# A change to a kernel

A Trainium2 kernel in raw Bass. Each change is traced through the code before it is run; then its result is given, and at the end why.

## The inputs

From the reference program:

~~~python
D_MODEL = 1024
BATCH = 1
SEQ = 256
DEPTH = 1
CTX_LEN = 256
GRID_W = 64
EPS = 1e-6
N_MOD = 6
GDN_HEADS = 8
GDN_HEAD_DIM = 128
GDN_WIDTH = GDN_HEADS * GDN_HEAD_DIM
GDN_CHUNK = 64
CONV_SIZE = 3
GLA_HEADS = 4
GLA_KEY_DIM = D_MODEL // 2
GLA_VALUE_DIM = D_MODEL
GLA_DK = GLA_KEY_DIM // GLA_HEADS
GLA_DV = GLA_VALUE_DIM // GLA_HEADS
GLA_GATE_RANK = 16
GLA_GATE_NORMALIZER = 16.0
GLA_CHUNK = 64
N_EXPERTS = 32
TOP_K = 4
D_EXPERT = D_MODEL
SWIGLU_LIMIT = 7.0
SWIGLU_ALPHA = 1.702
MOE_BLOCK = 128
IN_SPLITS = (GDN_WIDTH, GDN_WIDTH, GDN_WIDTH, GDN_WIDTH, 2 * GDN_HEADS, 2 * GDN_HEADS,
             GLA_KEY_DIM, GLA_KEY_DIM, GLA_VALUE_DIM, GLA_VALUE_DIM, 2 * GLA_GATE_RANK, 2 * D_MODEL)
D_IN = 4 * GDN_WIDTH + 4 * GDN_HEADS + 2 * GLA_KEY_DIM + 2 * GLA_VALUE_DIM + 2 * GLA_GATE_RANK + 2 * D_MODEL
F32 = jnp.float32
_first_inputs = first_inputs
_narrow_inputs = first_inputs
D_MIX = D_MODEL
N_HEADS_A = 8
HEAD_DIM_A = 64
Q_BLOCK = 128
N_HEADS_B = 8
def setup_inputs(seed=0):
    out = dict(first_inputs(seed))
    for name, value in second_inputs(seed + 1).items():
        if name != "x":
            out[name + "_2"] = value
    return out
def setup_inputs(seed=0):
    import zlib
    import numpy as np
    out = dict(_drawn_inputs(seed))
    spreads = {}
    factors = {'q_lat_norm_2': 4.714, 'conv_b_2': 6.953}
    for name, (base, spread) in spreads.items():
        noise = np.random.default_rng([zlib.crc32(name.encode()), seed]).standard_normal(out[name].shape)
        drawn = base * np.exp(spread * noise) if base else spread * noise
        out[name] = __import__('jax').numpy.asarray(drawn.astype(out[name].dtype))
    for name, factor in factors.items():
        out[name] = (out[name] * factor).astype(out[name].dtype)
    return out
~~~

## The kernel

This version passes the check below. Parts that the changes do not touch are left out, as marked.

~~~python
import math
from contextlib import ExitStack
import numpy as np
import concourse.bass as bass
from concourse import mybir
P = 128
D = 1024
KT = D // P
L = 256
NTILE = 2 * L // P
EPS = 1e-6
NMOD = 6
# ... lines 13 to 22 left out
GU_UNITS = KT // 2
# ... lines 24 to 39 left out
class Chain:
    def __init__(self, eng, sem, base=0):
        self.eng, self.sem, self.n = eng, sem, base
    def __call__(self, ins, n=1):
        ins.then_inc(self.sem, n)
        self.n += n
        self.eng.wait_ge(self.sem, self.n)
        return ins
class Scope:
# ... lines 49 to 62 left out
    def sem(self, name):
        self.used.append(self.nc.alloc_semaphore(name=self.stage + name))
        return self.used[-1]
    def sems(self, name, n):
        return [self.sem(f"{name}{i}") for i in range(n)]
# ... lines 68 to 76 left out
class Filler:
    def __init__(self, s, A, S):
        self.A, self.S = A, S
# ... lines 80 to 82 left out
        self.landed, self.stored = s.sems("fill_in", 6), s.sems("fill_stored", 2)
        self.home = [f % 2 + (2 if f in LENT else 4 if f in MOVED else 0) for f in range(FILL)]
        self.done, self.copied = s.sem("fill_done"), s.sem("fill_copied")
    def tokens(self, f):
        return slice(0, 2 * L) if f < NWHOLE else slice(L, 2 * L)
    def buffer(self, f):
        return (self.w, self.lent, self.w2)[self.home[f] // 2][:, f % 2]
    def earlier(self, f):
        return [g for g in range(f) if self.home[g] == self.home[f]]
    def load(self, sp, f):
        if f >= FILL:
            return
        before = self.earlier(f)
        if before:
            sp.wait_ge(self.done, before[-1] + 1)
        sp.dma_start(self.buffer(f), self.A.w_fill[f]).then_inc(self.landed[self.home[f]], 16)
    def ready(self, pe, f):
        pe.wait_ge(self.landed[self.home[f]], 16 * (len(self.earlier(f)) + 1))
# ... lines 101 to 108 left out
    def multiply(self, pe, f, bank):
        self.ready(pe, f)
        for c in range(KT):
            self.step(pe, f, c, bank)
# ... lines 113 to 118 left out
    def keep(self, act, f, bank, dst):
        act.wait_ge(self.done, f + 1)
        act.activation(dst, bank[:, 0:L], ACT.Copy).then_inc(self.copied, 1)
# ... lines 122 to 131 left out
def mix_in_stage(nc, A, C, S):
    NU = NMOD * D // 512
    HEAD = 4
    NPJ = 12
    NQ = 4
    with Scope(nc, "mix_in_") as s:
        wm = s.sb("wm", [P, HEAD - 1, KT, 512])
        ring = s.sb("pj_ring", [P, 2, KT, UNIT])
        ccol = s.sb("ccol", [P, KT, 2])
        ccolp = s.sb("ccolp", [P, KT, 32])
        modrow = s.sb("modrow", [P, 4, 512])
        bcol = s.sb("bcol", [P, NMOD * KT])
        gmix, gffn = s.sb("gmix", [P, KT]), s.sb("gffn", [P, KT])
        sel, selb = s.sb("sel", [P, 2]), s.sb("selb", [P, P])
# ... lines 146 to 161 left out
        junk = S.pq[:].rearrange("p a b -> p (a b)")[:, 0:D]
        pm = [s.ps(f"pm{n}", [P, 512]) for n in range(2)]
        pj = s.ps("pj", [P, 2, 2, 512])
# ... lines 165 to 171 stand in the diff
        s_pw, s_pf, s_pe, s_k = s.sems("pj_in", 2), s.sems("pj_full", 2), s.sems("pj_copied", 2), s.sem("taps")
# ... lines 173 to 182 stand in the diff
                pe.wait_ge(s_free[b], turn)
            return pm[b]
        def see_pm(eng, k):
            b, turn = TURN[k]
            eng.wait_ge(s_full[b], turn + 1)
            return pm[b]
# ... lines 189 to 194 stand in the diff
            return (n + NQ) % NPJ
        def latent(n):
            return unit_at(n) < NQ
        TAPS = [(dr, dc) for dr in (0, -1, 1) for dc in (-1, 0, 1) if (dr, dc) != (0, 0)]
        PER = [16 if latent(n) else 20 for n in range(NPJ)]
        TAPS_DONE = [sum(PER[:n + 1]) for n in range(NPJ)]
        with nc.Block() as block:
            @block.sync
            def _(sp):
                def unit(n):
                    z = n % 2
                    if n >= 2:
# ... lines 207 to 214 stand in the diff
                sp.dma_start(ccol[:], A.ccol).then_inc(s_cc, 16)
                sp.dma_start(xc, A.xall.rearrange("t p d -> p t d")).then_inc(s_x, 16)
                leading(0)
                for dst, src in ((C.const, A.consts), (bcol, A.b_mod_col), (gmix, A.norm_mix_col),
                                 (gffn, A.norm_ffn_col), (sel, A.sel)):
                    sp.dma_start(dst[:], src).then_inc(s_const, 16)
                leading(2)
                unit(0)
                leading(1)
                unit(1)
# ... lines 225 to 227 left out
                sp.dma_start(sm[:], A.scan_masks[0:32, 0:2]).then_inc(s_gi, 16)
                sp.dma_start(gcol[:], A.gate_cols).then_inc(s_gi, 16)
# ... lines 230 to 247 stand in the diff
                    S.fill.load(sp, f)
                sp.wait_ge(s_bs, 7)
                sp.dma_start(A.bias_split.rearrange("n p c -> p n c"), parts[:]).then_inc(s_o, 16)
# ... lines 251 to 262 left out
                sp.wait_ge(s_o, 112)
            @block.scalar
# ... lines 265 to 274 stand in the diff
                        act.wait_ge(s_tr, 2 * ((t + 2) % NTILE) + h + 1)
                        act.activation(S.hT[:, 4 * h:4 * h + 4, t * P:(t + 1) * P],
                                       pj[:, t % 2, h, :].rearrange("p (k n) -> p k n", k=4), ACT.Copy).then_inc(s_xt, 1)
                def project(n):
                    z, c = n % 2, span(n)
                    act.wait_ge(s_pf[z], n // 2 + 1)
                    if n >= 2:
                        act.wait_ge(s_k, TAPS_DONE[n - 2])
                    k = c.stop - c.start
                    for j in range(2):
                        act.activation(raw[:, z, j, 0:k], pj[:, z, j, 0:k], ACT.Copy)
                    for j in range(2):
                        t = 2 * unit_at(n) + j
                        dst = S.pq[:, t, :] if latent(n) else S.pkv[:, t - 8, :]
                        i = act.activation(dst, pj[:, z, j, 0:k], ACT.Copy, scale=cw[:, t, 4:5])
                    i.then_inc(s_pe[z], 1)
                act.wait_ge(s_cc, 16)
                act.wait_ge(s_z, 1)
                act.activation(ccolp[:, :, 0:2], ccol[:], ACT.Silu).then_inc(s_c, 1)
                act.wait_ge(s_x, 16)
                for n, t in enumerate((2, 3, 0, 1)):
# ... lines 296 to 299 left out
                mod_row(0)
                for t in (2, 3, 0, 1):
                    turned(t)
                mod_row(2)
                act.wait_ge(s_xt, 2 * NTILE)
                for half in range(2):
# ... lines 306 to 309 left out
                    if half == 0:
                        mod_row(1)
                        mod_row(3)
# ... lines 313 to 321 stand in the diff
                act.wait_ge(s_sp, 1)
                act.activation(nx[:], small[64:96, :], ACT.Copy).then_inc(s_sx, 1)
# ... lines 324 to 339 stand in the diff
                act.wait_ge(s_v, REST_AT)
# ... lines 341 to 352 stand in the diff
                        x8 = S.pkv[:, c.start + 4 * g:c.start + 4 * g + 4]
                        act.activation(x8, x8, ACT.Silu)
                    if c.start == 0:
                        S.fill.copy(act, 0, small)
                act.wait_ge(s_k, TAPS_DONE[NPJ - 1])
                act.activation(S.pq[:], S.pq[:], ACT.Silu)
                S.fill.copy(act, 1, pc)
            @block.tensor
            def _(pe):
                def mod_unit(n):
                    b = take_pm(pe, f"u{n}")
                    if n < HEAD:
# ... lines 365 to 372 stand in the diff
                            right = first[:, k, :] if n == HEAD - 1 else wm[:, z, k, :]
                            i = pe.matmul(b[32 * q:32 * q + 32, :], ccolp[:, k, :], right, start=(h == 0), stop=(h == 1))
                    i.then_inc(s_full[TURN[f"u{n}"][0]], 1)
                def columns(units, u0):
                    for n in units:
                        copied_pm(pe, f"u{n}")
                        for j in range(4):
# ... lines 380 to 389 stand in the diff
                        if t < 2:
                            pe.wait_ge(s_xt, 2 * t + h + 1)
# ... lines 392 to 404 left out
                def project(n):
                    z = n % 2
                    pe.wait_ge(s_pw[z], 16 * (n // 2 + 1))
                    if n >= 2:
                        pe.wait_ge(s_pe[z], n // 2)
                    project_part(n, range(KT)).then_inc(s_pf[z], 1)
                pe.wait_ge(s_c, 1)
                mod_unit(0)
# ... lines 413 to 415 left out
                mod_unit(2)
                columns([0, 2], 0)
                pe.wait_ge(s_pw[0], 16)
                project_part(0, range(KT // 2))
                mod_unit(1)
                pe.wait_ge(s_pw[1], 16)
                project_part(1, range(KT // 2), (0,))
                mod_unit(3)
                columns([1], 0)
                project_part(1, range(KT // 2), (1,))
# ... lines 426 to 434 stand in the diff
                pe.wait_ge(s_hc, KT)
                for k in range(KT // 2):
                    for h in range(2):
                        kk = k + h * KT // 2
# ... lines 439 to 463 stand in the diff
                    b = take_pm(pe, f"q{n}")
# ... lines 465 to 473 stand in the diff
                g.wait_ge(s_bi, 16)
                for n in range(3):
# ... lines 476 to 480 left out
            def _(v):
                link = Chain(v, s_v)
                done = {"taps": 0}
                def convolve(n):
                    z, image_only = n % 2, latent(n)
                    v.wait_ge(s_pe[z], n // 2 + 1)
                    last = {}
                    for dr, dc in TAPS:
                        for j in range(2):
                            t = 2 * unit_at(n) + j
                            out = S.pq[:, t, :] if image_only else S.pkv[:, t - 8, :]
                            for image in ((True,) if image_only or dr else (True, False)):
                                cols = slice(L, 2 * L) if image else slice(0, L)
                                dst = out if image_only else out[:, cols]
                                xin = raw[:, z, j, 0:L] if image_only else raw[:, z, j, cols]
                                wt = cw[:, t, 3 * (dr + 1) + dc + 1:3 * (dr + 1) + dc + 2]
                                width = GRID_W if image else L
                                nr = L // width
                                o = dst.rearrange("p (r w) -> p r w", w=width)
                                xx = xin.rearrange("p (r w) -> p r w", w=width)
                                r0, r1 = max(0, -dr), min(nr, nr - dr)
                                c0, c1 = max(0, -dc), min(width, width - dc)
                                oo = o[:, r0:r1, c0:c1]
                                if (j, image) in last:
                                    v.wait_ge(s_k, last[j, image])
                                v.scalar_tensor_tensor(oo, xx[:, r0 + dr:r1 + dr, c0 + dc:c1 + dc], wt, oo,
                                                       ALU.mult, ALU.add).then_inc(s_k, 1)
                                done["taps"] += 1
                                last[j, image] = done["taps"]
                    assert done["taps"] == TAPS_DONE[n]
                v.memset(ccolp[:], 0.0).then_inc(s_z, 1)
                v.memset(C.eps[:], EPS)
                v.wait_ge(s_const, 80)
                v.tensor_copy(selb[:], sel[:, 0:1].to_broadcast([P, P])).then_inc(s_sel, 1)
# ... lines 515 to 521 left out
                for half in range(2):
                    ks = slice(4 * half, 4 * half + 4)
                    v.wait_ge(s_col, 2 * half + 1)
                    for kind in range(2):
                        c = slice(KT * kind + ks.start, KT * kind + ks.stop)
                        v.tensor_tensor(mcol[:, c], pc[:, 2 * c.start:2 * c.stop].rearrange("p (k t) -> p k t", t=2),
# ... lines 528 to 532 left out
                    v.wait_ge(s_ab, 4 * half + 4)
                    if half == 0:
                        v.wait_ge(s_xt, 2 * NTILE)
# ... lines 536 to 549 stand in the diff
                link(v.scalar_tensor_tensor(x[:], small[0:32, :], gcol[:, 1:2], nx[:], ALU.add, ALU.add))
                link(v.tensor_scalar(nx[:], x[:], -1.0, None, ALU.mult))
                link(v.tensor_tensor(nx[:], nx[:], x[:], ALU.min))
                v.wait_ge(s_gb, 32)
                gates(4)
                v.wait_ge(s_a, 2)
                link(v.tensor_scalar(w[:], u[:], 1.0, None, ALU.add))
                convolve(3)
                link(v.tensor_tensor(S.lr[:], S.lr[:], small[32:64, :], ALU.add))
# ... lines 559 to 584 left out
                convolve(4)
                convolve(5)
                v.wait_ge(s_a, 6)
                for d, e in enumerate((u, w)):
# ... lines 589 to 602 stand in the diff
                    for d in range(2):
                        if n == 0:
                            v.tensor_copy(S.tokq[:, d, :, 0, :], col[:, :, 40 * d:40 * d + HA])
                            i = v.tensor_copy(S.tokq[:, d, :, 2, :], col[:, :, 64 + 40 * d:64 + 40 * d + HA])
# ... lines 607 to 614 stand in the diff
QUANT_AT = REST_AT + 2
def delta_scan_stage(nc, A, C, S):
    DK = float(P) ** -0.5
# ... lines 618 to 632 left out
    USES = []
    USES += [("v", t, g) for t in range(NTILE) for g in g2]
    USES += [("kn", h) for h in range(HA)]
    USES += [("qn", b) for b in range(HA // 2)]
    for t in range(NTILE):
        USES += [(kind, t, g) for kind in (("kg", "qg") if t >= 2 else ("kg",)) for g in g2]
    USES += [("k", t, g) for t in range(NTILE) for g in g2]
    for kind in ("y5", "d5"):
        USES += [(kind, d, c) for d in d2 for c in range(2)]
    USES += [("e5", d, c) for c in range(2) for d in d2]
    for kind in ("y6", "d6"):
        USES += [(kind, d, t) for t in range(NTILE) for d in d2]
    for n in range(NTILE):
        for kind in (("ks",) if n else ()) + ("vn",):
            USES += [(kind, n, d, g) for d, g in BATCH]
        for d, g in BATCH:
            USES += [("o", n, d, g)] if n >= 2 else []
            USES += [("kv", n, d, g)] if n < NTILE - 1 else []
    RING = 6
    TURN = {u: (i % RING, i // RING) for i, u in enumerate(USES)}
    assert len(TURN) == len(USES)
    with Scope(nc, "delta_scan_") as s:
# ... lines 655 to 665 left out
        S.fill.lent = st[:].rearrange("p a h n -> p (a h n)").rearrange("p (z k n) -> p z k n", z=2, k=KT)
# ... lines 667 to 682 left out
        full, free = s.sems("bank_full", RING), s.sems("bank_free", RING)
        F0, F1 = FILL_AT["delta_scan"]
        s_in, s_row = s.sem("tables_in"), s.sems("rows_in", 2)
        s_sqk, s_sqq = s.sem("k_squared"), s.sem("q_squared")
        s_ln, s_rtk, s_rtq, s_nk, s_nq = (s.sem(n) for n in ("logs", "k_roots", "q_roots", "k_normed", "q_normed"))
        s_mk, s_dm = s.sems("mask_added", 2), s.sems("decay_done", 2)
        s_x0, s_z = s.sem("x_start"), s.sem("tl_zeroed")
        s_bs, s_bl, s_sub, s_xs = s.sems("m_stored", 2), s.sem("m_in"), s.sems("column", 2), s.sems("x_stored", 2)
        s_x1, s_x2, s_x3 = s.sems("x_first_in", 2), s.sems("x_second_in", 2), s.sems("x_rest_in", 2)
        s_qr, s_qe, s_qg, s_eg, s_s = s.sems("q_rows_in", 2), s.sems("q_decay", 2), s.sems("qg_done", 2), s.sem("end_decay"), s.sem("state_done")
        def flat(b):
            return bank[b][:].rearrange("p h n -> p (h n)")
        def take(eng, u):
            b, turn = TURN[u]
            if turn:
                eng.wait_ge(free[b], turn)
            return bank[b]
        def see(eng, u):
            b, turn = TURN[u]
            eng.wait_ge(full[b], turn + 1)
            return bank[b]
        def copied(eng, u):
            b, turn = TURN[u]
            eng.wait_ge(free[b], turn + 1)
# ... lines 707 to 711 left out
        def store_m(eng, d):
            for g in g2:
                copied(eng, ("kg", NTILE - 1, g))
            for b in range(NB):
                eng.dma_start(A.block_m[d].rearrange("(a b) (j i) -> b j a i", b=NB, j=BLK)[b],
                              tt[d][:].rearrange("p t h n -> p (t h) n")[quad(b), :, quad(b)]).then_inc(s_bs[d], 16)
        def load_m(eng, d):
            eng.wait_ge(s_bs[d], 16 * NB)
            eng.dma_start(bm[d].rearrange("p j i -> p (j i)"), A.block_m[d]).then_inc(s_bl, 16)
        def store_blocks(eng, d):
            eng.wait_ge(s_sub[d], NSUB + 1)
            eng.dma_start(A.block_t[d], xt[d].rearrange("p i c -> p (i c)")).then_inc(s_xs[d], 16)
            eng.wait_ge(s_sub[d], NSUB + 2)
            eng.dma_start(A.block_tt[d], xx[d].rearrange("p c i -> p (c i)")).then_inc(s_xs[d], 16)
        def low(eng, d, b, sem):
            eng.dma_start(tl[d][:].rearrange("p t h n -> p (t h) n")[quad(b), :, LC[d, b]:LC[d, b] + BLK],
                          A.block_t[d].rearrange("(a b) (i c) -> b i a c", b=NB, i=BLK)[b]).then_inc(sem, 16)
        def diagonal(eng, d, b, sem):
            eng.dma_start(tt[d][:].rearrange("p t h n -> p (t h) n")[quad(b), :, quad(b)],
                          A.block_tt[d].rearrange("(a b) (c i) -> b c a i", b=NB, c=BLK)[b]).then_inc(sem, 16)
        with nc.Block() as block:
# ... lines 733 to 778 left out
            def _(act):
# ... lines 780 to 843 left out
                for n in range(NTILE):
                    for i, (d, g) in enumerate(BATCH):
# ... lines 846 to 881 left out
            def _(v):
# ... lines 883 to 963 left out
                for n in range(NTILE):
                    if n:
                        for i, (d, g) in enumerate(BATCH):
# ... lines 967 to 972 left out
                    for i, (d, g) in enumerate(BATCH):
# ... lines 974 to 984 left out
                        if n >= 2:
                            b = see(v, ("o", n, d, g))
                            dst = S.oa[:, heads[g], (t - 2) * P:(t - 1) * P]
                            if n == 2:
                                m = v.tensor_copy(dst, b[:])
                            else:
                                copied(v, ("o", 2, 1 - d, g))
                                m = v.tensor_tensor(dst, dst, b[:], ALU.add)
                            m.then_inc(freesem(("o", n, d, g)), 1)
            @block.tensor
            def _(pe):
                fill = lambda f: S.fill.multiply(pe, f, fbank[f % 2])
                def turn(kind, src, t, g):
                    b = take(pe, (kind, t, g))
                    for h in range(HALF):
                        m = pe.transpose(b[:, h, :], src[:, HALF * g + h, t * P:(t + 1) * P], C.ident)
# ... lines 1001 to 1005 left out
                for h in range(HA):
                    pe.wait_ge(s_sqk, h // HALF + 1)
                    take(pe, ("kn", h))
                    pe.matmul(flat(TURN["kn", h][0]), C.ones, sq[:, h, :], start=True, stop=True).then_inc(fullsem(("kn", h)), 1)
                fill(3)
                pe.wait_ge(s_sqq, 1)
                for b in range(HA // 2):
                    take(pe, ("qn", b))
                    pe.matmul(flat(TURN["qn", b][0]), C.ones, sqq[:, 2 * b:2 * b + 2, :].rearrange("p h n -> p (h n)"),
# ... lines 1015 to 1100 left out
                for n in range(NTILE):
                    if n:
                        for i, (d, g) in enumerate(BATCH):
# ... lines 1104 to 1109 left out
                    for i, (d, g) in enumerate(BATCH):
# ... lines 1111 to 1120 left out
                    for i, (d, g) in enumerate(BATCH):
# ... lines 1122 to 1136 left out
def linear_attention_stage(nc, A, C, S):
# ... lines 1138 to 1140 left out
    NH = HB
# ... lines 1142 to 1147 left out
    USES = [("z", d, h) for d in d2 for h in range(NH)]
    USES += [("v", t, u) for t in range(NTILE) for u in range(2)]
    USES += [("k", d, n) for d in d2 for n in range(STEPS)]
    USES += [("kv", n, d, u) for n in range(STEPS) for d in d2 for u in range(2)]
    USES += [("att", d, t, c) for d in d2 for c in range(2) for t in range(2)]
    USES += [("o", t, u) for t in range(2) for u in range(2)]
    RING = 6
    TURN = {u: (i % RING, i // RING) for i, u in enumerate(USES)}
    with Scope(nc, "linear_") as s:
# ... lines 1157 to 1183 left out
        full, free = s.sems("bank_full", RING), s.sems("bank_free", RING)
        s_in, s_tab, s_x = s.sem("gate_w_in"), s.sem("tables_in"), s.sem("projections_in")
        s_z, s_w, s_ln, s_l, s_gt, s_gc, s_rest, s_gl = (s.sems(n, 2) for n in (
            "z_biased", "exp_abs", "softplus", "log_gate", "tile_sums", "chunk_sums", "exponent", "end_decay"))
        s_ex, s_m = s.sems("exped", 2), s.sems("scaled", 2)
        s_zero, s_sum = s.sem("cleared"), s.sem("att_summed")
        def flat(u):
            return bank[TURN[u][0]][:].rearrange("p a n -> p (a n)")
        def take(eng, u):
            b, turn = TURN[u]
            if turn:
                eng.wait_ge(free[b], turn)
            return bank[b]
        def see(eng, u):
            b, turn = TURN[u]
            eng.wait_ge(full[b], turn + 1)
            return bank[b]
        def copied(eng, u):
            b, turn = TURN[u]
            eng.wait_ge(free[b], turn + 1)
# ... lines 1204 to 1207 left out
        with nc.Block() as block:
# ... lines 1209 to 1231 left out
            def _(pe):
                fill = lambda f: fills.multiply(pe, f, fbank[f % 2])
# ... lines 1234 to 1275 left out
                for d in d2:
                    for c, (kk, qq) in enumerate(((ka[d], qa[d]), (kc[d], qc[d]))):
# ... lines 1278 to 1304 left out
            def _(act):
                copy_fill = lambda f: fills.copy(act, f, fbank[f % 2])
                def exp_of(d, e, src, sc):
                    act.activation(ex[d][e % 2], src, ACT.Exp, scale=sc).then_inc(s_ex[d], 1)
# ... lines 1309 to 1371 left out
            def _(v):
                def less(dst, src, at_, n, flip):
                    c = src.rearrange("p h (c n) -> p h c n", n=n)
                    o = dst.rearrange("p h (c n) -> p h c n", n=n)
# ... lines 1376 to 1380 left out
                def scan(dst, src, mask, d):
# ... lines 1382 to 1387 left out
                def times(d, dst, e, x, sc, n):
                    v.wait_ge(s_ex[d], n)
                    v.scalar_tensor_tensor(dst, e, sc, x, ALU.mult, ALU.mult).then_inc(s_m[d], 1)
# ... lines 1391 to 1450 left out
def merge_route_stage(nc, A, C, S):
    with Scope(nc, "merge_") as s:
        block_of = lambda n: S.ring[:, n:n + 4, :].rearrange("p a b -> p (a b)")
        pz = block_of(0).rearrange("p (c n) -> p c n", n=L)
        w, s_w = [block_of(4 + 4 * n).rearrange("p (k n) -> p k n", k=KT) for n in range(2)], s.sems("branch_weights_in", 2)
# ... lines 1456 to 1473 left out
        (s_in, s_pz, s_wo, s_x, s_sq, s_ss, s_v, s_rt, s_sil, s_ya, s_pa, s_t, s_y, s_z, s_xs, s_rs, s_tr, s_h, s_xt, s_xta, s_ln, s_sqb, s_pb) = (
            s.sem(n) for n in ("in", "branch_gates_in", "wo_in", "x_in", "squared", "sums", "chain", "rooted", "silu", "gated",
# ... lines 1476 to 1478 left out
        s_re = s.sem("first_half_rest")
        s_rw, s_tab, s_wa, s_rb, s_br, s_l, s_e, s_p, s_r, s_m = (s.sem(n) for n in (
# ... lines 1481 to 1485 left out
        with nc.Block() as block:
# ... lines 1487 to 1539 left out
            def _(act):
# ... lines 1541 to 1563 left out
                def square(src, c):
                    act.activation(junk[:, 0:src.shape[1]], src, ACT.Square, accum_out=ss[:, c:c + 1]).then_inc(s_xs, 1)
# ... lines 1566 to 1765 left out
def load_expert_unit(sp, A, S, pair, u, z):
    dst = S.unit[z]
    if u < 2 * GU_UNITS:
        e, n = pair * 2 + u // GU_UNITS, u % GU_UNITS
        src = A.w_gu_units[bass.ds(e, 1), n].rearrange("e p n -> (e p) n")
    else:
        src = A.w_down_units[bass.ds(pair, 1), u - 2 * GU_UNITS].rearrange("e p n -> (e p) n")
    sp.dma_start(dst, src).then_inc(S.landed[z], 16)
def expert_programs(A, C, S, s, bank):
# ... lines 1775 to 1791 left out
    landed, unit = S.landed, S.unit
    (s_used, s_sel, s_gx, s_xT, s_selw, s_pt, s_put, s_glu, s_lin, s_sig, s_hid, s_tr, s_trc,
     s_yc, s_sc, s_ac, s_last, s_ended, s_bs, s_bd, s_mid, s_shift, s_xv) = (s.sem(n) for n in (
# ... lines 1795 to 1811 left out
    def sync(sp):
# ... lines 1813 to 1826 left out
        count = sp.value_load(S.count[0:1, 0:1], min_val=0, max_val=L)
# ... lines 1828 to 1853 left out
    def vector(v):
        def picks(e):
# ... lines 1856 to 1859 left out
            m.then_inc(s_sel, 1)
# ... lines 1861 to 1871 left out
        def add(it, q, done=s_ac):
# ... lines 1873 to 1920 left out
    def scalar(act):
# ... lines 1922 to 1927 left out
        def gates(it):
            for j in range(2):
                act.wait_ge(s_glu, it * 2 + (j + 1))
                act.activation(sig, glu, ACT.Sigmoid, scale=ALPHA).then_inc(s_sig, 1)
# ... lines 1932 to 1950 left out
    def tensor(pe):
# ... lines 1952 to 1960 left out
        def arrived(it, n, odd):
            return it * (2 * PER) + (16 * ((PER * odd + n) // RING + 1) - 2 * PER * odd)
        def ups(it, odd):
            pe.wait_ge(s_xT, it + 1)
            pe.wait_ge(s_bs, it + 1)
            for j in range(2):
# ... lines 1967 to 1971 left out
                for k in range(KT):
                    u = j * GU_UNITS + k // 2
                    z, r0 = slot(u, odd), 2 * F * (k % 2)
                    if k % 2 == 0:
                        pe.wait_ge(landed[z], arrived(it, u, odd))
# ... lines 1977 to 1983 left out
        def spread(it, added):
            pe.wait_ge(s_put, it + 1)
            for q in range(4):
                t, h = q // 2, q % 2
                if q < 2:
                    pe.wait_ge(s_yc, it * 2 + (h + 1))
                else:
                    pe.wait_ge(*added(q - 1))
                pe.matmul(yb[h], put[:, t * P:(t + 1) * P], ysb[:, h, :],
                          start=True, stop=True).then_inc(s_sc, 1)
        def added_before(it):
            return lambda n: (s_ac, it * 4 + (4 + n))
        def middle(it, odd, more):
# ... lines 1997 to 2001 left out
            if more:
                pe.wait_ge(s_sel, it + 2)
# ... lines 2004 to 2016 left out
            for n in range(4):
                u = 2 * GU_UNITS + n
                z = slot(u, odd)
                pe.wait_ge(landed[z], arrived(it, u, odd))
# ... lines 2021 to 2029 left out
        def body(p, ask):
            first = p * PAIRS
            pe.wait_ge(s_sel, first + 1)
# ... lines 2033 to 2054 left out
HD = 64
NOPE, ROPE = 64, 32
# ... lines 2057 to 2072 left out
def second_layer_programs(A, C, S, s, bank, out):
    HQ = NOPE + ROPE
# ... lines 2075 to 2119 left out
    pu, py, pt = [bank[n][:].rearrange("p (r a) n -> p r (a n)", r=2) for n in (2, 3)], (0, 1, 6, 7), (4, 5)
    s_w = s.sems("w_in", 3)
    u_in, d_in = s.sems("up_in", 2), s.sems("down_in", 2)
    d_free = s.sems("down_used", 2)
    up, conv, gel, hidden = s.sems("up_done", 2), s.sems("conv_done", 2), s.sems("gelu_done", 2), s.sems("hid_done", 2)
    (s_g2, s_ze, s_x2, s_xr, s_xn, s_t2, s_l2, s_h2, s_k, s_yd, s_zs, s_zr, s_zd, s_out, s_ra) = (s.sem(n) for n in (
        "ffn_gains_in", "zeroed_sums", "x2_done", "x2_roots", "xn2_done", "x2_turned", "hT2_low", "hT2_high", "taps",
        "down_done", "out2_squares", "out2_roots", "out2_done", "stored", "root_chain"))
    (s_gc, s_gf, s_up, s_bias, s_wo, s_z, s_m, s_gg, s_t, s_ha, s_hd, s_p, s_c, s_sq, s_rt, s_n, s_xd, s_rr) = (s.sem(n) for n in (
        "gains_in", "final_gain_in", "up_in", "key_bias_in", "wo_in", "z_done", "scaled", "gains_joined", "z_turned", "hT_low",
        "hT_high", "projected", "copied", "squares", "roots", "norms", "x_done", "scale_done"))
    (s_lt, s_ct, s_u, s_qe, s_v, s_d, s_q, s_zq, s_qa, s_q2, s_qb, s_kb) = (s.sem(n) for n in (
        "latents_turned", "latents_copied", "up_done", "up_copied", "chain", "turned_by_angle", "q_turned", "zeroed",
        "q_copied", "latent_q_turned", "latent_q_copied", "latent_k_copied"))
    (s_s, s_b, s_ng, s_e, s_pt, s_pc, s_o, s_r, s_y, s_ys, s_yr, s_yt, s_tc, s_f, s_po, s_yo, s_os, s_or, s_on) = (
        s.sem(n) for n in (
# ... lines 2136 to 2188 left out
    def tensor(pe):
        def project(v, t):
            c, n = BLOCKS[v]
            g = 2 * v + t
            pe.wait_ge(s_w[v % 3], 16 * (v // 3 + 1))
            if v == 0:
                pe.wait_ge(s_ha, t + 1)
                pe.wait_ge(s_hd, t + 1)
            if g >= 4:
                pe.wait_ge(s_c, g - 3)
            for k in range(KT):
                m = pe.matmul(flat(4 + g % 4)[:, 0:n], hT[:, k, t * P:(t + 1) * P], wi[:, v % 3, k, 0:n],
                              start=(k == 0), stop=(k == KT - 1))
            m.then_inc(s_p, 1)
# ... lines 2203 to 2299 left out
        def multiply(a, t, h, b):
            pe.wait_ge(s_tc, 2 * a + t + 1)
            for k in range(4):
                m = pe.matmul(b[:].rearrange("p a n -> p (a n)"), yT[:, 4 * a + k, t * P:(t + 1) * P],
                              wo[:, 4 * a + k, 512 * h:512 * h + 512], start=(k == 0), stop=(k == 3))
            m.then_inc(s_po, 1)
# ... lines 2306 to 2389 left out
    def scalar(act):
        def square(src, c):
            act.activation(junk[:, 0:src.shape[1]], src, ACT.Square, accum_out=stat[:, c:c + 1]).then_inc(s_sq, 1)
# ... lines 2393 to 2456 left out
        for n, (a, t, c) in enumerate(STEPS):
# ... lines 2458 to 2461 left out
            src = sc[:, n % 2] if a == 0 else pS[n % 3]
# ... lines 2463 to 2484 left out
        def root_of(src, c, ready, n, sem):
            act.wait_ge(*ready)
            act.activation(junk[:], src, ACT.Square, accum_out=stat[:, c:c + 1]).then_inc(s_ys, 1)
            act.wait_ge(s_ys, n)
            act.activation(rstd[:, c:c + 1], stat[:, c:c + 1], ACT.Sqrt, scale=1.0 / D, bias=C.eps[:]).then_inc(sem, 1)
# ... lines 2490 to 2518 left out
    def vector(v):
# ... lines 2520 to 2554 left out
        for t in range(2):
            cos, sin = rope[:, 0, t, :], rope[:, 1, t, :]
            v.wait_ge(s_u, 2 * t + 1)
            for g in range(2):
                src = flat(g)[:, 0:4 * HQ].rearrange("p (h n) -> p h n", n=HQ)
# ... lines 2560 to 2562 left out
            for g in range(2):
                src = flat(2 + g).rearrange("p (h n) -> p h n", n=NOPE + HD)
# ... lines 2565 to 2612 left out
        for n, (a, t, c) in enumerate(STEPS):
# ... lines 2614 to 2616 left out
            if a == 0:
# ... lines 2618 to 2621 left out
                src, neg = sc[:, n % 2], -1.0
            else:
                src, neg = pS[n % 3], -HQ ** -0.5
            v.tensor_reduce(mx[:, n % 2, :], src, AX, ALU.max).then_inc(s_b, 1)
# ... lines 2626 to 2735 left out
def build(nc, A, out):
    with Scope(nc) as s:
        C, S = Bag(), Bag()
        C.const = s.sb("const", [P, 2, P])
        C.ident, C.ones = C.const[:, 0, :], C.const[:, 1, :]
        C.eps = s.sb("eps", [P, 1])
        S.a2, S.b2 = s.sb("a2", [P, KT]), s.sb("b2", [P, KT])
        S.g = s.sb("gates", [P, 2, D])
        S.g1, S.g2 = S.g[:, 0, :], S.g[:, 1, :]
        with Scope(nc) as mix:
# ... lines 2746 to 2760 left out
            S.count = mix.sb("count", [P, 1], I32)
            S.ring, S.landed = mix.sb("expert_ring", [P, 12, 2 * D]), mix.sems("expert_landed", EXPERT_RING)
# ... lines 2763 to 2821 left out
def tables():
# ... lines 2823 to 2839 left out
    count = (abs(q - k) <= 64).astype(np.float64) + ((q - k) % 4 == 0) + ((q - k) % 16 == 0)
# ... lines 2841 to 2875 left out
~~~

## The check

Each version is built for the chip and then run in the instruction-level simulator with its race detector on. The run must end, and the outputs must be finite and agree with the reference within bounds. A version can fail by a data race, a semaphore race, a deadlock, NaN or inf, wrong values, a read of memory that it has not written, or a refusal by the build. The simulator fills memory that was never written with NaN and refuses most reads of bytes that still belong to an earlier tile.

## Change 1, to the kernel above

~~~diff
--- before.py
+++ after.py
@@ -165,7 +165,7 @@
         pc, small = s.ps("pc", [P, 512]), s.ps("small", [P, 512])
         s_cc, s_c, s_z, s_const, s_x, s_gb, s_w, s_w2 = (s.sem("cond_in"), s.sem("cond_silu"), s.sem("cond_zero"), s.sem("tables_in"),
                                                          s.sem("x_in"), s.sem("gate_bias_in"), s.sems("mod_first_in", HEAD),
-                                                         s.sems("mod_later_in", 2))
+                                                         s.sems("mod_later_in", HEAD - 1))
         s_full, s_free = s.sems("pm_full", 2), s.sems("pm_free", 2)
         s_col, s_ss, s_rv, s_rs, s_xn = s.sem("columns"), s.sem("squares"), s.sem("mean_square"), s.sem("rstd"), s.sem("xn")
         s_tr, s_xt, s_ab, s_ht, s_hc = s.sem("x_turned"), s.sem("x_copied"), s.sem("affine"), s.sem("hT_latent"), s.sem("hT_context")
@@ -173,10 +173,11 @@
         s_sw, s_cw, s_gi, s_sp, s_sx = s.sem("small_in"), s.sem("conv_w_in"), s.sem("gate_in"), s.sem("small_done"), s.sem("small_copied")
         s_bi, s_bs = s.sem("bias_in"), s.sem("bias_split")
         s_v, s_a, s_o, s_sel = s.sem("gate_chain"), s.sem("gate_act"), s.sem("rows_out"), s.sem("selected")
-        USES = ["u0", "u2", "u1", "u3", "u4", "u5", "b4", "b5", "u6", "u7", "u8", "u9", "u10", "u11", "b10", "b11", "q0", "q1"]
+        s_md = s.sem("mod_products")
+        USES = ["u0", "u2", "u1", "u3", "b4", "b5", "q0", "q1", "u10", "u11", "b10", "b11"]
         TURN = {k: (i % 2, i // 2) for i, k in enumerate(USES)}
-        COL_READY = {4: 3, 5: 3, 6: 3, 7: 3, 10: 4, 11: 4}
-        SPREAD_READY = {8: "b4", 9: "b5"}
+        VEC = (4, 10)
+        PAIR_DONE = {n: 2 * KT * (n // 2 - 1) for n in range(*VEC)}
         def take_pm(pe, k):
             b, turn = TURN[k]
             if turn:
@@ -189,6 +190,10 @@
         def copied_pm(eng, k):
             b, turn = TURN[k]
             eng.wait_ge(s_free[b], turn + 1)
+        def home(n):
+            return (n - HEAD) % (HEAD - 1)
+        def arrived(eng, n):
+            eng.wait_ge(s_w2[home(n)], 16 * ((n - HEAD) // (HEAD - 1) + 1))
         def span(n):
             return slice(L, 2 * L) if latent(n) else slice(0, 2 * L)
         def unit_at(n):
@@ -207,8 +212,11 @@
                         sp.wait_ge(s_pf[z], n // 2)
                     sp.dma_start(ring[:, z], A.w_in_units[unit_at(n)]).then_inc(s_pw[z], 16)
                 def later(n):
-                    z = n % 2
-                    see_pm(sp, f"u{n - 2 if n >= HEAD + 2 else z}")
+                    z = home(n)
+                    if n < HEAD + 3:
+                        see_pm(sp, f"u{z}")
+                    else:
+                        sp.wait_ge(s_md, PAIR_DONE[n - 3])
                     sp.dma_start(wm[:, z], A.w_mod_units[n]).then_inc(s_w2[z], 16)
                 def leading(n):
                     sp.dma_start(wm[:, n] if n < HEAD - 1 else first, A.w_mod_units[n]).then_inc(s_w[n], 16)
@@ -230,18 +238,19 @@
                 sp.dma_start(bias[:], A.bias_blocks).then_inc(s_bi, 16)
                 later(4)
                 later(5)
+                later(6)
                 sp.dma_start(S.g1, A.b_mod[:, 2 * D:3 * D].to_broadcast([P, D])).then_inc(s_gb, 16)
                 sp.dma_start(S.g2, A.b_mod[:, 5 * D:6 * D].to_broadcast([P, D])).then_inc(s_gb, 16)
                 unit(2)
                 unit(3)
-                later(6)
+                later(7)
+                later(8)
                 unit(4)
-                later(7)
-                unit(5)
-                for n in range(6, 10):
-                    later(n + 2)
+                later(9)
+                later(10)
+                for n in range(5, 11):
                     unit(n)
-                unit(10)
+                later(11)
                 unit(11)
                 F0, F1 = FILL_AT["mix_in"]
                 for f in range(F0, F1):
@@ -265,10 +274,8 @@
             def _(act):
                 def mod_row(n):
                     b = see_pm(act, f"u{n}")
-                    if n in COL_READY:
-                        act.wait_ge(s_col, COL_READY[n])
-                    if n in SPREAD_READY:
-                        see_pm(act, SPREAD_READY[n])
+                    if n >= VEC[1]:
+                        act.wait_ge(s_col, 4)
                     act.activation(modrow[:, n % 4, :], b[:], ACT.Copy).then_inc(s_free[TURN[f"u{n}"][0]], 1)
                 def turned(t):
                     for h in range(2):
@@ -313,9 +320,7 @@
                 act.wait_ge(s_cw, 16)
                 project(0)
                 project(1)
-                mod_row(4)
                 project(2)
-                mod_row(5)
                 project(3)
                 act.wait_ge(s_gi, 32)
                 act.activation(al[:], gcol[:, 0:1], ACT.Exp).then_inc(s_a, 1)
@@ -324,16 +329,12 @@
                 act.activation(S.lr[:], small[96:128, :], ACT.Copy).then_inc(s_sx, 1)
                 act.wait_ge(s_v, 3)
                 act.activation(u[:], nx[:], ACT.Exp).then_inc(s_a, 1)
-                mod_row(6)
                 act.wait_ge(s_v, 4)
                 act.activation(r[:], w[:], ACT.Ln).then_inc(s_a, 1)
                 act.activation(bs[:], x[:], ACT.Sigmoid).then_inc(s_a, 1)
                 project(4)
-                mod_row(7)
                 project(5)
-                mod_row(8)
                 project(6)
-                mod_row(9)
                 act.wait_ge(s_v, ROWS_AT)
                 act.activation(u[:], rows[0][:], ACT.Exp).then_inc(s_a, 1)
                 act.activation(w[:], rows[1][:], ACT.Exp).then_inc(s_a, 1)
@@ -341,12 +342,10 @@
                 for d in range(2):
                     i = act.activation(quant[32 * d:32 * d + 32, 1, :], dd[d][:], ACT.Exp)
                 i.then_inc(s_a, 1)
-                project(7)
+                for n in range(7, NPJ):
+                    project(n)
                 mod_row(10)
-                project(8)
                 mod_row(11)
-                for n in range(9, NPJ):
-                    project(n)
                 act.wait_ge(s_k, TAPS_DONE[7])
                 for c in (slice(0, HA), slice(HA, 2 * HA)):
                     for g in range(2):
@@ -365,8 +364,8 @@
                         z = n
                         pe.wait_ge(s_w[n], 16)
                     else:
-                        z = n % 2
-                        pe.wait_ge(s_w2[z], 16 * (n // 2 - 1))
+                        z = home(n)
+                        arrived(pe, n)
                     for h in range(2):
                         for q in range(4):
                             k = 4 * h + q
@@ -380,10 +379,21 @@
                             c = 4 * (n - u0) + j
                             i = pe.matmul(pc[:, 2 * c:2 * c + 2], modrow[:, n % 4, j * P:(j + 1) * P], sel[:], start=True, stop=True)
                     i.then_inc(s_col, 1)
+                def later_columns(units, u0):
+                    pe.wait_ge(s_md, PAIR_DONE[units[-1]])
+                    for n in units:
+                        for j in range(4):
+                            c = 4 * (n - u0) + j
+                            i = pe.matmul(pc[:, 2 * c:2 * c + 2], modrow[:, n % 4, j * P:(j + 1) * P], C.ones[:, 0:2],
+                                          start=True, stop=True)
+                    i.then_inc(s_col, 1)
                 def spread(n):
-                    copied_pm(pe, f"u{n}")
+                    if n < VEC[1]:
+                        pe.wait_ge(s_md, PAIR_DONE[n])
+                    else:
+                        copied_pm(pe, f"u{n}")
                     b = take_pm(pe, f"b{n}")
-                    pe.matmul(b[:], selb[:], modrow[:, n % 4, :], start=True, stop=True).then_inc(s_full[TURN[f"b{n}"][0]], 1)
+                    pe.matmul(b[:], C.ones if n < VEC[1] else selb[:], modrow[:, n % 4, :], start=True, stop=True).then_inc(s_full[TURN[f"b{n}"][0]], 1)
                 def turn(t):
                     pe.wait_ge(s_xn, (t + 2) % NTILE + 1)
                     for h in range(2):
@@ -426,9 +436,7 @@
                 columns([3], 0)
                 for n in range(2):
                     project_part(n, range(KT // 2, KT)).then_inc(s_pf[n], 1)
-                mod_unit(4)
                 project(2)
-                mod_unit(5)
                 project(3)
                 pe.wait_ge(s_sw, 16)
                 pe.wait_ge(s_ht, KT)
@@ -439,25 +447,12 @@
                         i = pe.matmul(small[W_SMALL * h:W_SMALL * (h + 1), :], ws[:, kk, :], S.hT[:, kk, :],
                                       start=(k == 0), stop=(k == KT // 2 - 1))
                 i.then_inc(s_sp, 1)
-                pe.wait_ge(s_sel, 1)
                 spread(4)
                 spread(5)
-                mod_unit(6)
-                project(4)
-                mod_unit(7)
-                project(5)
-                mod_unit(8)
-                project(6)
-                mod_unit(9)
-                columns([6, 7, 8, 9], 6)
-                project(7)
-                mod_unit(10)
+                for n in range(4, 8):
+                    project(n)
+                later_columns([6, 7, 8, 9], 6)
                 project(8)
-                mod_unit(11)
-                project(9)
-                spread(10)
-                spread(11)
-                project(10)
                 pe.wait_ge(s_v, QUANT_AT + 1)
                 pe.wait_ge(s_a, 7)
                 for n in range(2):
@@ -465,9 +460,15 @@
                     for t in range(NTILE):
                         i = pe.transpose(b[:, t * P:(t + 1) * P], quant[:, n, t * P:(t + 1) * P], C.ident)
                     i.then_inc(s_full[TURN[f"q{n}"][0]], 1)
-                project(11)
-                for f, b in enumerate((small, pc)):
-                    S.fill.multiply(pe, f, b)
+                for n in range(9, NPJ):
+                    project(n)
+                mod_unit(10)
+                mod_unit(11)
+                S.fill.multiply(pe, 0, small)
+                pe.wait_ge(s_sel, 1)
+                spread(10)
+                spread(11)
+                S.fill.multiply(pe, 1, pc)
             @block.gpsimd
             def _(g):
                 link = Chain(g, s_bs)
@@ -536,14 +537,35 @@
                     for k in range(ks.start, ks.stop):
                         v.tensor_scalar(S.hT[:, k, L:2 * L], S.hT[:, k, L:2 * L], a1[:, 0, k:k + 1], mcol[:, k, 0:1],
                                         ALU.mult, ALU.add).then_inc(s_ht, 1)
+                def mod_products(u0):
+                    spread_out = {8: "b4", 9: "b5"}
+                    for n in (u0, u0 + 1):
+                        arrived(v, n)
+                        if n in spread_out:
+                            see_pm(v, spread_out[n])
+                    v.wait_ge(s_col, 3)
+                    count = PAIR_DONE[u0] - 2 * KT
+                    for k in range(KT):
+                        for n in (u0, u0 + 1):
+                            dst, src = modrow[:, n % 4, :], wm[:, home(n), k, :]
+                            if k == 0:
+                                m = v.tensor_scalar(dst, src, ccolp[:, k, 0:1], None, ALU.mult)
+                            else:
+                                v.wait_ge(s_md, count - 1)
+                                m = v.scalar_tensor_tensor(dst, src, ccolp[:, k, 0:1], dst, ALU.mult, ALU.add)
+                            m.then_inc(s_md, 1)
+                            count += 1
                 def gates(u0):
                     for n in (u0, u0 + 1):
                         b = see_pm(v, f"b{n}")
                         dst = S.g[:, n // 6, 512 * (n % 2):512 * (n % 2) + 512]
                         v.tensor_tensor(dst, b[:], dst, ALU.add).then_inc(s_free[TURN[f"b{n}"][0]], 1)
                 v.wait_ge(s_cw, 16)
-                for n in range(3):
-                    convolve(n)
+                mod_products(4)
+                convolve(0)
+                convolve(1)
+                mod_products(6)
+                convolve(2)
                 v.wait_ge(s_gi, 32)
                 v.wait_ge(s_sp, 1)
                 v.wait_ge(s_sx, 2)
@@ -589,14 +611,14 @@
                     link(v.tensor_scalar(quant[64 + 32 * d:96 + 32 * d, 0, :], e[:], -1.0, None, ALU.mult))
                 assert link.n == QUANT_AT
                 convolve(6)
+                mod_products(8)
+                convolve(7)
                 v.wait_ge(s_col, 4)
                 link(v.tensor_tensor(mcol2[:], pc[:, 0:4 * KT].rearrange("p (k t) -> p k t", t=2),
                                      deep(bcol[:, 3 * KT:5 * KT], 2), ALU.add))
                 link(v.scalar_tensor_tensor(S.a2[:], mcol2[:, KT:2 * KT, 0], 1.0, gffn[:], ALU.add, ALU.mult))
                 link(v.tensor_copy(S.b2[:], mcol2[:, 0:KT, 0]))
-                for n in range(7, 10):
-                    convolve(n)
-                gates(10)
+                convolve(8)
                 for n in range(2):
                     b = see_pm(v, f"q{n}")
                     col = b[:].rearrange("p (t c) -> p t c", c=P)
@@ -607,8 +629,9 @@
                         else:
                             i = v.tensor_copy(S.tokq[:, d, :, 3, :], col[:, :, 40 * d:40 * d + HA])
                     i.then_inc(s_free[TURN[f"q{n}"][0]], 1)
-                convolve(10)
-                convolve(11)
+                for n in range(9, NPJ):
+                    convolve(n)
+                gates(10)
 ROWS_AT = 17
 ENDS_AT = ROWS_AT + 2
 REST_AT = ENDS_AT + 5
~~~

### Trace

1. The diff, hunk by hunk.
 - `s_w2` grows from 2 to 3 semaphores, and `s_md` is new.
 - `USES` shrinks to 12 bank uses. `COL_READY` and `SPREAD_READY` go; `VEC` and `PAIR_DONE` appear.
 - `home`/`arrived` map units 4..11 onto three `wm` slots.
 - `later` waits on `u0..u2` or on `s_md`, and the SP load order changes.
 - `mod_row` loses its old waits, and ACT no longer copies units 4..9.
 - PE: `later_columns` is new, `spread` takes `C.ones` for 4 and 5, and units 10 and 11 move to the end, with the `s_sel` wait.
 - DVE: `mod_products` for pairs 4, 6 and 8; `convolve` and `gates(10)` move.

2. Arithmetic. Formerly a unit gave rows `32*q + {0,1}` in PSUM, and `sel` summed them. `mod_products` instead forms, per partition, the sum over k of `ccolp[:, k, 0:1] * wm[:, home(n), k, :]`; a ones matmul sums the partitions. `selb` took only `sel[:, 0:1]`, so column 0 suffices for `spread`. For 6..9 `later_columns` writes column 0 into both columns of `pc`. Are both needed? `a2` and `b2` read `mcol2[..., 0]` only. `C.ones` is also the partition-sum operand in `delta_scan_stage`. Values agree.

3. Slots. `home`: 4→0, 5→1, 6→2, 7→0, 8→1, 9→2, 10→0, 11→1. `arrived` thresholds are 16 for 4..6, 32 for 7..9, 48 for 10 and 11. `PAIR_DONE` is 16, 16, 32, 32, 48, 48 for 4..9. Loads 4, 5, 6 wait for full `u0`, `u1`, `u2`, whose matmuls read `wm[0..2]`. Load 7 waits 16 (unit 4 read), 8 waits 16 (unit 5), 9 waits 32 (unit 6), 10 waits 32 (unit 7), 11 waits 48 (unit 8). Each slot's last reader is covered. A second increment on one `s_w2` is issued only after DVE passed `arrived` for the first, so two loads never share a count in flight.

4. Is `wm[:, 2]`, idle before after `u2`, aliased by another buffer? The deciding definitions (lines 146 to 161) are left out; the printed allocation makes it a slot of `wm`, and nothing printed writes it otherwise.

5. `s_md` inside `mod_products(4)`: count starts at 0. The k=0 products raise it to 1 and 2. At k=1, n=4 waits `count - 1` = 1, its own first product; n=5 waits 2. The last one, k=7 n=5, waits 14, which is its k=6 product, and ends at 16. Pair 6 starts at 16 and pair 8 at 32, ending at 48. The Trainium skill says the Vector engine's drain does not make a same-engine read-after-write safe; these waits supply what is needed. Operands are SBUF tensors on all partitions with one `[P,1]` scalar, the same form as in `convolve`: legal.

6. `modrow` rows are `n % 4`. Pair 4 writes rows 0 and 1, last read by `columns([0, 2])` and `columns([1])`; pair 6 writes rows 2 and 3, last read by `columns([3])`. `v.wait_ge(s_col, 3)` covers all. Pair 8 rewrites rows 0 and 1, read by `spread(4)` and `spread(5)`; `see_pm(v, "b4")` and `"b5"` cover those. `mod_row(10)` and `mod_row(11)` write rows 2 and 3 after `s_col >= 4`, posted by the last matmul of `later_columns`. `ccolp` was written by ACT, then PE after `s_c`, then `s_col`: ordered before DVE reads.

7. Banks. `TURN`: u0(0,0), u2(1,0), u1(0,1), u3(1,1), b4(0,2), b5(1,2), q0(0,3), q1(1,3), u10(0,4), u11(1,4), b10(0,5), b11(1,5). PE takes them in exactly that order. Frees on bank 0: ACT u0, ACT u1, DVE `gates(4)`, DVE q0, ACT u10, DVE b10. That is 1, 2, 3, 4, 5, 6, each after the previous take. `copied_pm` for u10 waits 5, as does taking b10. Closed, for bank 1 equally.

8. `pc`: `later_columns` waits `s_md` 48, which follows the DVE's earlier `mcol` reads in its FIFO; PE also holds `s_ht`. The next writer, `fill 1`, comes after PE's `s_v >= QUANT_AT + 1`, the `mcol2` read. `link.n == QUANT_AT` stays asserted before `convolve(6)`, and `mod_products` does not use `link`, so the count still names that read. `s_sel` is waited before the first `selb` use. `C.ones` travels with `C.ident` in `C.const`, under `s_const`, which DVE awaited before the `s_ht` and `s_md` posts that PE waits on.

9. Is there a cycle at the start? `mod_products(4)` needs loads 4 and 5, issued before `unit(2)`, and `s_col` 3. `later(7)` needs 16 from it. `mod_products(6)` follows `convolve(1)`, which needs only ACT `project(1)`; load 7 stands ahead of `unit(4)` on SP. `later(9)` then passes at 32. PE `spread(4)` needs 16 and bank 0 freed twice. None depends on itself.

10. Middle. ACT `project(4)` needs `convolve(2)`, which follows `mod_products(6)`: satisfied from step 9. `convolve(6)` needs ACT `project(6)`, PE `project(6)` and `unit(6)`, which waits on PE `project(4)`. `mod_products(8)` needs loads 8 and 9, both issued before `unit(5)`. PE `later_columns` then sees 48. `convolve(7)` needs PE `project(7)`, which stands before `later_columns`, and ACT `project(7)`, behind `REST_AT`, whose links precede `convolve(6)`. So `mcol2` runs and PE passes `QUANT_AT + 1`.

11. End. `unit(10)` waits on PE `project(8)`, which precedes the q transposes. `later(11)` waits 48, already posted; `unit(11)` waits on PE `project(9)`. q0 is released after `convolve(8)`, which needs ACT and PE `project(8)` only. PE `mod_unit(10)` follows `project(11)` and needs bank 0 freed 4 times. ACT reaches `mod_row(10)` after `project(11)`, which needs `convolve(9)`. `gates(10)` follows `convolve(11)` while PE has issued `spread(11)`, waiting only on ACT's copies. Then ACT waits `TAPS_DONE` and copies the fills. Every chain ends.

12. Weighing. No fault follows from printed lines. The riskiest new access is the DMA of unit 9 into `wm[:, 2]` while DVE consumes slots; `sp.wait_ge(s_md, PAIR_DONE[n - 3])` closes it at 32. The residual doubt is an unseen alias of `wm[:, 2]`. The forecast is that the version passes.

Verdict before the run: it passes the check (chance of passing: 82 in 100).

### Result

The version passed the check. It also gave the right result on a Trainium2 chip.

## Why change 1 passed

A near version deadlocked:

~~~text
DeadlockException: Deadlock detected!
simulate(): machine quiescent with 7 timeline(s) still parked — deadlock:
  Core 0: SP waits for DVE, DVE waits for ACT, ACT waits for PE, PE waits for SP.
  The program has branches, so an instruction said to be still to come may never run.
  Core 0: SP is stuck at I-95 (DMACopy, kernel.py:220): mix_in_mod_products (Sem155) is 32 and must be >= 48. DVE I-1156 (TensorScalarPtr, kernel.py:555) would add 1, but comes 25 instructions after I-1110, where DVE is stuck; 15 more instructions would add to it.
[cut]
~~~

From that version to this one:

~~~diff
--- before.py
+++ after.py
@@ -249,8 +249,8 @@
                 later(9)
                 later(10)
-                unit(5)
+                for n in range(5, 11):
+                    unit(n)
                 later(11)
-                for n in range(6, NPJ):
-                    unit(n)
+                unit(11)
                 F0, F1 = FILL_AT["mix_in"]
                 for f in range(F0, F1):
@@ -343,10 +343,8 @@
                     i = act.activation(quant[32 * d:32 * d + 32, 1, :], dd[d][:], ACT.Exp)
                 i.then_inc(s_a, 1)
-                for n in range(7, 10):
+                for n in range(7, NPJ):
                     project(n)
                 mod_row(10)
                 mod_row(11)
-                for n in range(10, NPJ):
-                    project(n)
                 act.wait_ge(s_k, TAPS_DONE[7])
                 for c in (slice(0, HA), slice(HA, 2 * HA)):
@@ -463,14 +461,13 @@
                         i = pe.transpose(b[:, t * P:(t + 1) * P], quant[:, n, t * P:(t + 1) * P], C.ident)
                     i.then_inc(s_full[TURN[f"q{n}"][0]], 1)
-                project(9)
+                for n in range(9, NPJ):
+                    project(n)
                 mod_unit(10)
                 mod_unit(11)
-                project(10)
-                project(11)
+                S.fill.multiply(pe, 0, small)
                 pe.wait_ge(s_sel, 1)
                 spread(10)
                 spread(11)
-                for f, b in enumerate((small, pc)):
-                    S.fill.multiply(pe, f, b)
+                S.fill.multiply(pe, 1, pc)
             @block.gpsimd
             def _(g):
~~~

The easiest place to break is the in-order SP queue. `later(11)` refills `wm[:, 1]` only after `sp.wait_ge(s_md, PAIR_DONE[n - 3])`, which for unit 8 is 2*8*3 = 48. Only the 16 products of `mod_products(8)` bring `s_md` from 32 to 48, and on DVE they follow `convolve(6)`. That waits for ACT `project(6)`, hence PE `project(6)`, hence the weights of `unit(6)`.

The near version issued `unit(5)`, then `later(11)`, then `unit(6)` onward, so SP blocked ahead of the load that its own wait needed. The message fits: SP stuck with `mix_in_mod_products` at 32, needing 48; I-1156 and 15 more increments, 16 in all, still to come; and the ring SP, DVE, ACT, PE, SP. I-95 is the load of unit 11, for only `later(11)` makes SP wait for 48 on `s_md`.

Here `for n in range(5, 11): unit(n)` precedes `later(11)`. `unit(10)` waits for PE `project(8)`, which stands behind `later_columns` and its wait for 48. The wait of `later(11)` is therefore already met when SP reaches it. The rule comes from the code and the message: a queue must not wait on a count whose producers need a later entry of that queue.

The trace in hindsight. The forecast was right. Steps 10 and 11 decided it: `unit(6)` needs only PE `project(4)`, and `unit(10)` puts 48 before `later(11)`. Step 12 ranked the load of unit 9 as riskiest; the near run shows the order around `later(11)` was the tender point.

Step 6 is false: rows 2 and 3 "last read by `columns([3])`"; row 2 is last read by `columns([0, 2])`, and `s_col` 3 covers both. Step 11 is false: `spread` "waiting only on ACT's copies"; it also waits for `s_sel` and stands behind `S.fill.multiply(pe, 0, small)`. Step 1 is false that `mod_row` "loses its old waits": units 10 and 11 keep `act.wait_ge(s_col, 4)`, which `COL_READY` gave before. None of these changes the end.

Step 4 rested on left-out lines; the pass shows no alias that harmed this run.

To carry over. When weight loads are reordered on one queue, and one load waits for work on its slot's previous contents, trace what that work needs and check that none of it is loaded later on the same queue.
